# A change to a kernel

A Trainium2 kernel in raw Bass. Each change is traced through the code before it is run; then its result is given, and at the end why.

## The inputs

From the reference program:

~~~python
D_MODEL = 1024
BATCH = 1
SEQ = 256
DEPTH = 4
N_MIXERS = 3
EPS = 1e-6
SB_HEAD_DIM = 64
SB_HEADS = D_MODEL // SB_HEAD_DIM
Q_BLOCK = 128
CHUNK = 128
SG_WIDTH = D_MODEL
SG_GROUPS = 8
SG_HEAD_DIM = SG_WIDTH // SG_GROUPS
SSM_GROUP = 16
SSM_GROUPS = D_MODEL // SSM_GROUP
SSM_STATE = 64
DT_MIN = 1e-3
DT_MAX = 1e-1
D_FF = 2816
CONV_K = 3
N_A = (DEPTH + 2) // 3
N_B = (DEPTH + 1) // 3
N_C = DEPTH // 3
DEPTH_2 = 1
GRID_W = 64
CTX_LEN = 256
ROPE_THETA = 10000.0
V_HEAD_DIM = 128
QK_NOPE_DIM = 128
QK_ROPE_DIM = 64
Q_LORA_RANK = 256
KV_LORA_RANK = 256
MLA_HEADS = D_MODEL // (2 * V_HEAD_DIM)
MLA_WIDTH = MLA_HEADS * V_HEAD_DIM
QK_HEAD_DIM = QK_NOPE_DIM + QK_ROPE_DIM
HGRN_KEY_DIM = 128
HGRN_VAL_DIM = 128
HGRN_HEADS = D_MODEL // (2 * HGRN_VAL_DIM)
HGRN_WIDTH = HGRN_HEADS * HGRN_KEY_DIM
CHUNK_2 = 64
MIX_WIDTH = MLA_WIDTH + HGRN_HEADS * HGRN_VAL_DIM
IN_COLS = sum(IN_SIZES)
D_FF_2 = -(-8 * D_MODEL // (3 * 256)) * 256
_drawn_inputs = setup_inputs
def setup_inputs(seed=0):
    out = dict(first_inputs(seed))
    for name, value in second_inputs(seed + 1).items():
        if name != "x":
            out[name + "_2"] = value
    return out
def setup_inputs(seed=0):
    import zlib
    import numpy as np
    out = dict(_drawn_inputs(seed))
    spreads = {}
    factors = {'sg_norm_g': 2.915,
     'ssm_lam_re': 8.0,
     'ssm_log_dt': 2.725,
     'ssm_b_re': 3.581,
     'ssm_b_im': 3.573,
     'ssm_c_re': 3.613,
     'ssm_c_im': 3.474,
     'ffn_conv_b': 4.426,
     'ctx_2': 4.007,
     'g_norm_mix_2': 3.686,
     'g_norm_ffn_2': 3.736,
     'g_q_norm_2': 8.0,
     'w_uq_2': 2.977,
     'g_kv_norm_2': 8.0,
     'lb_fwd_2': 7.446,
     'lb_bwd_2': 8.0,
     'g_hgrn_norm_2': 8.0}
    for name, (base, spread) in spreads.items():
        noise = np.random.default_rng([zlib.crc32(name.encode()), seed]).standard_normal(out[name].shape)
        drawn = base * np.exp(spread * noise) if base else spread * noise
        out[name] = __import__('jax').numpy.asarray(drawn.astype(out[name].dtype))
    for name, factor in factors.items():
        out[name] = (out[name] * factor).astype(out[name].dtype)
    return out
~~~

## The kernel

This version passes the check below. Parts that the changes do not touch are left out, as marked.

~~~python
from contextlib import ExitStack
import numpy as np
import concourse.bass as bass
from concourse import mybir
F32 = mybir.dt.float32
R32 = mybir.dt.float32r
BF16 = mybir.dt.bfloat16
ALU = mybir.AluOpType
ACT = mybir.ActivationFunctionType
AX = mybir.AxisListType
P = 128
T = 256
D = 1024
KT = D // P
EPS = 1e-6
UNIT = 2048
RING = 3
# ... lines 18 to 23 left out
STARTS = [sum(n for _, n in PLAN[:i]) for i in range(len(PLAN) + 1)]
UNITS = STARTS[-1]
MODS = (STARTS[7], 8), (STARTS[14], 16)
# ... lines 27 to 32 left out
    return s
# ... lines 34 to 40 stand in the diff
def vector_columns():
    at, n = {}, 0
# ... lines 43 to 47 left out
        at[name] = n
        n += k
    return at, n
VC, NVEC = vector_columns()
GAINS = VC["sg_norm_g"]
CI, CNU, CNO, CON, CMK, CTR, CRT, CTB, CRO = 0, 128, 256, 384, 512, 640, 768, 832, 896
NCST = 960
QHEADS = 4
NOPE, ROPE = 128, 64
CH = 64
# ... lines 58 to 68 left out
        self.acc = 0
# ... lines 70 to 74 left out
def program(nc, wst, vec, cst, xin, sgw, sgb, sbc, ctxin, ropes, out):
    with ExitStack() as ctx:
# ... lines 77 to 80 left out
        raw = sb("raw", [P, RING, UNIT])
        whi = sb("whi", [P, RING, UNIT], R32)
        wlo = sb("wlo", [P, RING, UNIT], R32)
        XH = sb("XH", [P, KT, 2 * T], R32)
        XL = sb("XL", [P, KT, 2 * T], R32)
        HH = sb("HH", [P, 2, T], R32)
        HL = sb("HL", [P, 2, T], R32)
        XT = sb("XT", [P, KT, T])
        AR = sb("AR", [P, 20480])
        VEC = sb("VEC", [P, NVEC])
        CST = sb("CST", [P, NCST])
# ... lines 92 to 94 left out
        MODV = sb("MODV", [P, 6 * KT, 2])
        MODG = sb("MODG", [P, 2, KT, 2])
        SM = sb("SM", [P, 512])
        PS = ctx.enter_context(nc.psum_tensor("PS", [P, 8, 512], F32))
        def ar(off, *shape):
            n = int(np.prod(shape))
            v = AR[:, off:off + n]
            if len(shape) == 2:
                return v.rearrange("p (a b) -> p a b", b=shape[1])
            if len(shape) == 3:
                return v.rearrange("p (a b c) -> p a b c", b=shape[1], c=shape[2])
            return v
        ident, negU, negones, ones = (CST[:, o:o + P] for o in (CI, CNU, CNO, CON))
        tril = CST[:, CTR:CTR + P]
        rt = CST[:, CRT:CRT + 64]
        def vcol(name, i):
            return VEC[:, VC[name] + i:VC[name] + i + 1]
        SCP = SM[:, 256:512].rearrange("p (k s) -> p k s", s=32)
        MROW = AR[:, 2048:2560], AR[:, 4096:4608], AR[:, 4096:4608]
        UA = ar(0, 2, 2, T)
        DG = AR[:, 1024:1280]
        SQ = ar(2048, KT, T)
# ... lines 117 to 122 left out
        B0 = 6144
        XN = ar(B0, KT, T)
        RMSC, RCOL = SM[:, 248:250], SM[:, 250:252]
# ... lines 126 to 138 left out
        TC = ar(B0 + 12288, 32, 64)
        TS = ar(B0 + 10240, 32, 64)
        MG = ar(B0 + 4096, 32, 64)
# ... lines 142 to 159 stand in the diff
        DT = VEC[:, VC["log_dt"]:VC["log_dt"] + 32]
        AR64, AI64, JRE, JIM, JA, JB, JC, JD = (SM[:, 32 * i:32 * i + 32] for i in range(8))
        V2 = ar(0, 4, 512)
        KN = ar(2048, QHEADS, 512)
# ... lines 164 to 166 left out
        QN = ar(6144, QHEADS, T)
# ... lines 168 to 171 left out
        HQ = ar(18432, 4, T)
        HG = ar(19456, 4, T)
# ... lines 174 to 186 left out
        ATS = ar(2048, 2, 2, 256)
# ... lines 188 to 192 left out
        LBM, LBS, LBV, OML = (SM[:, 48 + 8 * i:56 + 8 * i].rearrange("p (d h) -> p d h", d=2) for i in range(4))
        EL = [SM[:, 80 + 16 * d:96 + 16 * d].rearrange("p (h c) -> p h c", c=4) for d in range(2)]
        names = ["const_in", "vec_in", "x_in", "sg_in", "s5_in", "w_hi", "w_lo", "w_used", "pp_taken",
                 "sq_ready", "norm_sum", "rms_ready", "rstd_ready", "xn_ready", "op_hi", "op_lo", "conv0",
                 "conv1", "silu_ready", "hid_ready", "hh_ready", "hl_ready", "x_in2", "gain_in", "square", "square_sum", "col_sum", "rmsc_ready",
# ... lines 198 to 205 stand in the diff
                 "roped", "mla_s", "mla_mx", "mla_p", "mla_pn", "mla_t", "mla_pt", "mla_o", "mla_om", "lb_d",
# ... lines 207 to 209 left out
        S = {n: sem(n) for n in names}
        w_loaded = [sem(f"w_loaded{i}") for i in range(RING)]
        block = ctx.enter_context(nc.Block())
        @block.sync
        def _(sp):
            sp.dma_start(VEC[:, 0:GAINS], vec[:, 0:GAINS]).then_inc(S["gain_in"], 16)
            sp.dma_start(XT[:, 0:4, :], xin[:, 0:4, :]).then_inc(S["x_in"], 16)
            sp.dma_start(raw[:, 0, :], wst[0]).then_inc(w_loaded[0], 16)
# ... lines 218 to 222 left out
            def load(u0, j, it=None):
# ... lines 224 to 232 left out
                src = wst[u] if it is None else wst[bass.ds(u + step, 1)].squeeze(0)
# ... lines 234 to 253 left out
        def _(act):
# ... lines 255 to 262 left out
            def ahead(u):
                while t.s < limit(u) and t.s <= split_index(u) + 2:
                    split_hi(t.s)
                    t.s += 1
# ... lines 267 to 425 left out
            def gating(i):
# ... lines 427 to 447 left out
                for n in range(4):
                    act.wait_ge(S["gy_ready"], n + 1)
                    act.activation(XH[:, 2 * n:2 * n + 2, T:2 * T], GU[:, 2 * n:2 * n + 2, :], ACT.Copy)\
                        .then_inc(S["op_hi"], 1)
# ... lines 452 to 455 left out
            def silu_c(n):
                act.wait_ge(S["scp_nil"], n)
                act.activation(SCP[:, :, 0:2], VEC[:, VC["c"]:VC["c"] + 2 * KT].rearrange("p (k s) -> p k s", s=2),
                               ACT.Silu).then_inc(S["silu_c"], 1)
            def sines():
# ... lines 461 to 480 stand in the diff
                        ahead(t.u)
                        used(t.u)
                        act.activation(SG[:, j % 2, :], PS[:, 4 + t.pp % 2, T:2 * T], ACT.Sigmoid)\
                            .then_inc(S["glu_sig"], 1)
                        t.u += 1
                        t.pp += 1
                    act.wait_ge(S["glu_mul"], 2 * mp + 2)
# ... lines 488 to 644 left out
        def _(dve):
            t = Tally()
            def split_lo(s, it=None):
                u, r = unit_of(s), s % RING
                step = 0 if it is None else it
                dve.wait_ge(S["w_hi"], s + 1 + RING * step)
                dve.tensor_tensor(wlo[:, r, :], raw[:, u % RING, :], whi[:, r, :].bitcast(F32), ALU.subtract)\
                    .then_inc(S["w_lo"], 1)
            def ahead(u):
                while t.s < limit(u) and t.s <= split_index(u) + 2:
                    split_lo(t.s)
                    t.s += 1
            def used(u):
                dve.wait_ge(S["w_used"], u + 1)
            def low(dst, src, hi, n):
                dve.wait_ge(S["op_hi"], n)
                dve.tensor_tensor(dst, src, hi.bitcast(F32), ALU.subtract).then_inc(S["op_lo"], 1)
# ... lines 662 to 687 left out
            def scales():
# ... lines 689 to 692 left out
                for c in range(2):
                    ins = dve.tensor_scalar(DG[:, c * P:(c + 1) * P], ident, RCOL[:, c:c + 1], None, ALU.mult)
# ... lines 695 to 712 left out
            def modulation_rows(n, bank):
                if n:
                    dve.wait_ge(S["mod_sum"], n)
# ... lines 716 to 725 stand in the diff
                name = ("g_mix", "g_ffn")[i]
                g = VEC[:, VC[name]:VC[name] + KT].unsqueeze(2).broadcast_to([P, KT, 2])
                dve.scalar_tensor_tensor(MODG[:, i], sc, 1.0, g, ALU.add, ALU.mult).then_inc(S["mod_gain"], 1)
# ... lines 729 to 743 left out
            def ffn(layer, conv=True, aside=None, then=None):
                u0, q0, up0, hid0 = t.u, t.pp, t.up, t.hid
                def take(j, it=None):
                    k = 0 if it is None else it
                    u = u0 + 2 + 3 * (j // 2 - 1) + j % 2 if j >= 2 else u0 + j
                    bank = PS[:, 4 + (q0 + j) % 2, :].rearrange("p (a b) -> p a b", a=2)
# ... lines 750 to 752 left out
                def up(j, it=None):
                    k = 0 if it is None else it
                    bank = PS[:, 4 + (q0 + j) % 2, :].rearrange("p (a b) -> p a b", a=2)
                    if conv:
                        dve.wait_ge(S["conv0"], up0 + j + 1 + 2 * k)
                        for back in (1, 2):
                            for i in range(2):
# ... lines 760 to 762 left out
                                ins = dve.scalar_tensor_tensor(y, UA[:, j % 2, i, 0:T - back], w, y, ALU.mult, ALU.add)
# ... lines 764 to 864 left out
            def angles(n):
                big = 12582912.0
                if n == 0:
                    dve.wait_ge(S["s5_dt"], 1)
                    link(dve.tensor_scalar(PH, DT, 1.0 / (2 * np.pi), None, ALU.mult))
                    link(dve.tensor_tensor(PH, PH, LI, ALU.mult))
# ... lines 871 to 877 stand in the diff
                if n in (0, 2):
                    link(dve.tensor_scalar(PHN, PHT, big, None, ALU.add))
                else:
                    dve.scalar_tensor_tensor((TS, TC)[n // 2], PHN, big, PHT, ALU.subtract, ALU.subtract)\
                        .then_inc(S["s5_angle"], 1)
                    dve.wait_ge(S["s5_angle"], n // 2 + 1)
            def gating(i):
# ... lines 885 to 914 left out
                for n in range(4):
# ... lines 916 to 921 left out
                    dve.tensor_tensor(gu, gu, GS[:, 2 * n:2 * n + 2, :], ALU.mult).then_inc(S["gy_ready"], 1)
# ... lines 923 to 929 left out
            def link(ins):
# ... lines 931 to 986 stand in the diff
                        link(ins)
                    dve.tensor_tensor_scan(wk[1], mg, wk[0], 0.0, ALU.mult, ALU.add)
# ... lines 989 to 1031 stand in the diff
                    if j == 1:
# ... lines 1033 to 1035 left out
                    dve.wait_ge(S["glu_sig"], j + 1)
# ... lines 1037 to 1039 left out
                    dve.tensor_tensor(XT[:, j, :], XT[:, j, :], CA[:, j % 2, 0, :], ALU.add)\
                        .then_inc(S["glu_mul"], 1)
# ... lines 1042 to 1277 left out
        def _(pe):
# ... lines 1279 to 1286 left out
            def x(k, a=0, b=T):
                return XH[:, k, a:b], XL[:, k, a:b]
# ... lines 1289 to 1297 stand in the diff
                pe.wait_ge(S["mod_rows"], n + 1)
                rows = ident.rearrange("p (q r) -> p q r", r=32)[:, :, 0:2]
# ... lines 1300 to 1314 left out
            def features(first=False, per=1, at=0, scales=None):
                b = fresh_bank()
                slot = unit_ready(t.u)
                for m in range(2):
                    for k in range(KT):
                        operand(first and m == 0, k, per)
                        mm = product(PS[:, b, m * T:(m + 1) * T], w(slot, k * 256 + m * P, k * 256 + m * P + P),
                                     x(k, at, at + T), k == 0, k == KT - 1)
                        scale_sums(scales, m, k)
                mm.then_inc(S["w_used"], 1)
                t.u += 1
# ... lines 1326 to 1484 left out
            def last_mixer():
# ... lines 1486 to 1624 left out
                for i in range(4):
# ... lines 1626 to 1646 left out
                    for d in range(2):
                        c = 3 - i if d else i
                        r = slice(64 * (c % 2), 64 * (c % 2) + 64)
                        tok = slice(CH * c, CH * c + CH)
# ... lines 1651 to 1671 left out
                for part in range(2):
                    for n in range(2):
# ... lines 1674 to 1677 left out
                        for k in range(4 * part, 4 * part + 4):
                            if part and n == 0 and k % 2 == 0:
                                pe.wait_ge(S["op_lo"], t.op + k // 2)
# ... lines 1681 to 1683 left out
                        if part:
                            mm.then_inc(S["w_used"], 1)
# ... lines 1686 to 1689 left out
                features()
                sums(1)
# ... lines 1692 to 1753 stand in the diff
                t.op += 4
# ... lines 1755 to 1772 left out
        def _(pool):
            links = [0]
            def link(ins):
                links[0] += 1
                ins.then_inc(S["s5_step"], 1)
                pool.wait_ge(S["s5_step"], links[0])
            def discretize():
                pool.wait_ge(S["col_sum"], 4)
                def b64(v):
                    return v.unsqueeze(2).broadcast_to([P, 32, 64])
                def b16(v):
                    return v.unsqueeze(2).broadcast_to([P, 32, 16])
                pool.wait_ge(S["s5_dt"], 1)
                pool.wait_ge(S["s5_den"], 1)
# ... lines 1787 to 1792 left out
                link(pool.tensor_tensor(E5, E5, Z5, ALU.mult))
                for _ in range(8):
# ... lines 1795 to 1801 stand in the diff
                bre, bim, cre, cim = (SBC[:, :, 16 * i:16 * i + 16] for i in range(4))
                for g in range(2):
                    r = slice(64 * g, 64 * g + 64)
# ... lines 1805 to 1819 stand in the diff
                link(pool.tensor_tensor(T0, T0, T1, ALU.add))
                link(pool.tensor_tensor(CFR, T0, DEN, ALU.mult))
                link(pool.tensor_tensor(T0, MAG, LI, ALU.mult))
# ... lines 1823 to 1840 stand in the diff
                    ins = pool.tensor_tensor(SQ[:, 0:2, :], SQ[:, 0:2, :], SQ[:, 2 * mp:2 * mp + 2, :], ALU.add)
                    if mp < 3:
                        link(ins)
                ins.then_inc(S["square_sum"], 1)
            for n in range(4):
# ... lines 1846 to 1865 stand in the diff
    k, n = w.shape
    return w.reshape(k // P, P, n // 256, 256).transpose(2, 1, 0, 3).reshape(n // 256, P, -1)
def unit_ffn(w_a, w_g, w_down):
    both = np.stack([w_a.reshape(D, FT, P), w_g.reshape(D, FT, P)], axis=2).reshape(D, FT * 2 * P)
    up, down = unit_pairs(both), w_down.reshape(FT // 2, 2, P, D).transpose(0, 2, 1, 3).reshape(FT // 2, P, -1)
    order = [up[0:2]]
# ... lines 1872 to 1876 left out
def kernel(**inputs):
# ... lines 1878 to 1882 left out
    ffn = [unit_ffn(a["ffn_w_up"][i][:, :FF], a["ffn_w_up"][i][:, FF:], a["ffn_w_down"][i]) for i in range(4)]
# ... lines 1884 to 1890 stand in the diff
              unit_pairs(a["sb_w_qkv"][1]), unit_pairs(a["sb_w_o"][1]), ffn[3]]
    win, wuq, wukv = a["w_in_2"][0], a["w_uq_2"][0], a["w_ukv_2"][0]
    col = lambda i, n: unit_pairs(win[:, i:i + n])
    rows = lambda w: w.reshape(-1, P, w.shape[1]).transpose(1, 0, 2).reshape(P, -1)
# ... lines 1895 to 1903 left out
    cw, cb = a["ffn_conv_w"], a["ffn_conv_b"]
    taps = _np.concatenate([cw, cb[:, None]], axis=1).reshape(4, 4, 2, FT, P)
    taps = taps.transpose(4, 0, 3, 2, 1).reshape(P, -1)
    lb = lambda v: v.reshape(2, 4, P).transpose(2, 1, 0).reshape(P, 8)
    order = _np.array([4 * (2 * qd + kk) + 2 * j + e for qd in range(4) for j in range(2)
                       for kk in range(2) for e in range(2)])
    pairs = lambda v: v.reshape(32, P)[order].T
    vec = _np.concatenate([
        fm(a["norm_g"].reshape(-1)), fm(a["final_norm_g"]), fm(a["sg_norm_g"][0]), fm(a["ssm_d"][0]), taps,
        fm(a["b_mod_2"][0]), fm(a["g_norm_mix_2"][0]), fm(a["g_norm_ffn_2"][0]), fm(a["g_q_norm_2"][0]),
        fm(a["g_kv_norm_2"][0]), lb(a["lb_fwd_2"]), lb(a["lb_bwd_2"]), fm(a["g_hgrn_norm_2"][0]),
# ... lines 1915 to 1925 left out
    row, colm = _np.arange(T) // 64, _np.arange(T) % 64
# ... lines 1927 to 1934 left out
        swap], axis=1).astype(_np.float32)
    arrays = {
        "wst": stream, "vec": vec, "cst": cst,
        "x_in": a["x"][0].T.reshape(KT, P, T).transpose(1, 0, 2),
        "sgw": a["sg_w_s"][0].transpose(2, 0, 1),
        "sgb": _np.broadcast_to(a["sg_b"][0], (P, 8, P)),
        "sbc": _np.concatenate([a["ssm_b_re"][0].reshape(32, P, 16), a["ssm_b_im"][0].reshape(32, P, 16),
                                a["ssm_c_re"][0].transpose(0, 2, 1).reshape(32, P, 16),
                                a["ssm_c_im"][0].transpose(0, 2, 1).reshape(32, P, 16)], axis=2)[order].transpose(1, 0, 2),
        "ctxin": a["ctx_2"][0].T.reshape(KT, P, T).transpose(1, 0, 2),
        "ropes": ropes,
    }
    nc = _bacc.Bacc("TRN2", target_bir_lowering=False, num_devices=1)
# ... lines 1948 to 1955 left out
~~~

## The check

Each version is built for the chip and then run in the instruction-level simulator with its race detector on. The run must end, and the outputs must be finite and agree with the reference within bounds. A version can fail by a data race, a semaphore race, a deadlock, NaN or inf, wrong values, a read of memory that it has not written, or a refusal by the build. The simulator fills memory that was never written with NaN and refuses most reads of bytes that still belong to an earlier tile. The race detector takes semaphore waits and drains, with what follows from them, as order. Queue order serves between TensorE's matmuls and transposes, except in the row-tile case below; on another engine it does not order a compute instruction's write after an earlier compute instruction's read, whatever the distance. It also counts as data races, when nothing orders them, two engines on one PSUM bank and 32-partition quadrant, reads included; two matmuls from different row tiles of one tiling mode into one bank and quadrant; and two Pool instructions in which different Q7 cores both read or both write the same 16 partitions, the cores being counted from each operand's start partition. A wait on an engine's compute instruction covers its earlier compute instructions. Most reads of SBUF or PSUM bytes last written under another tensor's name are refused, padding included.

## Change 1, to the kernel above

~~~diff
--- before.py
+++ after.py
@@ -34,7 +34,7 @@
 def is_mod(u):
     return any(m <= u < m + n for m, n in MODS)
 def step5(s):
-    return 2 * (s // 8) + s % 2, s // 2 % 4
+    return s % 2, s // 2
 def quarters(d):
     first, second, whole = slice(0, CH // 2), slice(CH // 2, CH), slice(0, CH)
     return ((first, whole), (second, second)) if d == 0 else ((first, first), (second, whole))
@@ -142,18 +142,21 @@
         U5 = ar(B0 + 6144, KT, T)
         CRE = ar(B0 + 8192, 32, 32)
         CIM = ar(B0 + 9216, 32, 32)
-        BRE = ar(B0, KT, 2, P)
-        BIM = ar(B0 + 2048, KT, 2, P)
+        BX = [[ar(B0 + 2048 * (1 - ph) + 1024 * ri, KT, P) for ri in range(2)] for ph in range(2)]
+        C2RE, C2IM = ar(4096, 32, 32), ar(5120, 32, 32)
+        C2D = [ar(B0 + 7168 + 512 * i, 32, 16) for i in range(2)]
         SBC = ar(B0 + 2048, 32, 64)
         PHT = ar(4096, 32, 64)
         PHN = ar(2048, 32, 64)
-        XBR, XBI = ar(4096, 32, 32), ar(5120, 32, 32)
-        BT = [ar(B0 + 512 * i, 32, 16) for i in range(4)]
-        W5 = [[AR[:, 2048 * a + 512 * i:2048 * a + 512 * i + 512] for i in range(4)] for a in range(3)]
+        K0T = VEC[:, VC["conv"]:VC["conv"] + 256].rearrange("p (k n) -> p k n", n=32)
+        XB = [[ar(o + 1024 * ri, 32, 32) for ri in range(2)] for o in (B0, 4096)]
+        X1T = ar(0, 32, 32)
+        BT = ar(B0 + 6656, 32, 16)
+        W5 = [[AR[:, 2048 * a + 512 * i:2048 * a + 512 * i + 512] for i in range(4)] for a in range(2)]
         def s5(i):
             return AR[:, B0 + 6144 + 32 * i:B0 + 6176 + 32 * i]
-        Z5, E5, MAG, ARE, AIM, CFR, CFI, T0, T1, AER, AEI = (s5(i) for i in range(11))
-        PH, NN = SM[:, 8:40], SM[:, 40:72]
+        Z5, E5, MAG, CFR, CFI, T0, T1, AER, AEI, MAG2, A2R, A2I = (s5(i) for i in range(12))
+        PH, NN, SIN1, COS1, PH2, ARE, AIM = (SM[:, 8 + 32 * i:40 + 32 * i] for i in range(7))
         DEN, DENI = (MODV[:, 16 * i:16 * i + 16, :].rearrange("p a b -> p (a b)") for i in range(2))
         LR = VEC[:, VC["lam_re"]:VC["lam_re"] + 32]
         LI = VEC[:, VC["lam_im"]:VC["lam_im"] + 32]
@@ -198,8 +201,8 @@
                  "rcol_ready", "diag_ready", "row_sum", "rstd_row", "conv2", "gu_ready", "y_out", "acc_taken", "acc_ready", "setup",
                  "zc_ready", "ex_ready", "ln_ready", "sp_ready", "wb_ready", "sc_ready", "c_ready", "o_ready",
                  "gss_ready", "grms_ready", "grstd_ready", "gvn_ready", "mix_ready", "gs_ready", "gtril",
-                 "gy_ready", "glu_sig", "glu_mul", "link", "s5_step", "s5_dt", "s5_den", "s5_bt", "s5_moved",
-                 "s5_clear", "s5_angle", "s5_table", "s5_xb", "s5_turned", "s5_b", "bu_ready", "bu_mult",
+                 "gy_ready", "glu_sig", "glu_mul", "link", "s5_step", "s5_dt", "s5_den", "s5_bt", "s5_set", "s5_c2", "s5_k0",
+                 "s5_angle", "s5_table", "s5_xb", "s5_turned", "s5_b", "bu_ready", "bu_mult",
                  "v_ready", "scan_ready", "rot_ready", "x5_ready", "jump", "jump_parts", "y5_ready", "y5_sum",
                  "gelu5", "silu_c", "scp_nil", "mod_rows", "mod_sum", "mod_vec", "ctx_in", "mod_gain",
                  "normed", "wide_taken", "csq", "csum", "crms", "crinv", "cnormed", "kv_part", "q_out", "rot",
@@ -461,20 +464,37 @@
                 for i, tab in enumerate((TS, TC)):
                     act.wait_ge(S["s5_angle"], i + 1)
                     act.activation(tab, tab, ACT.Sin, scale=-6.283185).then_inc(S["s5_table"], 1)
+                act.activation(SIN1, PH, ACT.Sin, scale=6.283185).then_inc(S["s5_table"], 1)
+                act.activation(COS1, COS1, ACT.Sin, scale=-6.283185).then_inc(S["s5_table"], 1)
+            def turned(ph):
+                if ph == 0:
+                    act.wait_ge(S["s5_set"], 1)
+                act.wait_ge(S["s5_turned"], ph + 1)
+                for ri in range(2):
+                    act.activation(BX[ph][ri], PS[:, 2 * ri:2 * ri + 2, :].rearrange("p a (k n) -> p (a k) n", n=P),
+                                   ACT.Copy).then_inc(S["s5_b"], 1)
             def state_space(i):
                 scales()
                 for n in range(4):
                     ahead(t.u)
                     t.u += 1
                     t.pp += 1
+                    if n == 1:
+                        turned(0)
+                act.wait_ge(S["s5_k0"], 1)
+                turned(1)
+                act.activation(K0T, PS[:, 7, 0:256].rearrange("p (k n) -> p k n", n=32), ACT.Copy)\
+                    .then_inc(S["s5_b"], 1)
                 silu_c(1)
                 t.u += MODS[0][1]
-                for c in range(4):
-                    act.wait_ge(S["y5_sum"], c + 1)
-                    y = U5[:, :, 64 * c:64 * c + 64]
+                for b in range(4):
+                    act.wait_ge(S["y5_sum"], b + 1)
+                    y = U5[:, 2 * b:2 * b + 2, :]
                     act.activation(y, y, ACT.Gelu_apprx_tanh).then_inc(S["gelu5"], 1)
-                    act.wait_ge(S["gelu5"], c + 1)
-                    act.activation(XH[:, :, T + 64 * c:T + 64 * c + 64], y, ACT.Copy).then_inc(S["op_hi"], 1)
+                    act.wait_ge(S["gelu5"], b + 1)
+                    act.activation(XH[:, 2 * b:2 * b + 2, T:2 * T], y, ACT.Copy).then_inc(S["op_hi"], 1)
+                    if b == 2:
+                        ahead(t.u)
                 t.op += 4
                 def ready(mp):
                     for j in (2 * mp, 2 * mp + 1):
@@ -716,10 +736,9 @@
                 dve.tensor_copy(MROW[n], PS[:, bank, :]).then_inc(S["mod_rows"], 1)
             def modulated(n, bank):
                 dve.wait_ge(S["mod_sum"], n + 1)
-                dve.tensor_tensor(MODV[:, 16 * n:16 * n + 16, :].rearrange("p (q c) r -> p q c r", c=4),
-                                  PS[:, bank, 0:32].rearrange("p (c q r) -> p q c r", q=4, r=2),
+                dve.tensor_tensor(MODV[:, 16 * n:16 * n + 16, :], PS[:, bank, 0:32].rearrange("p (m r) -> p m r", r=2),
                                   VEC[:, VC["b_mod"] + 16 * n:VC["b_mod"] + 16 * n + 16]
-                                  .rearrange("p (q c) -> p q c", c=4).unsqueeze(3).broadcast_to([P, 4, 4, 2]),
+                                  .unsqueeze(2).broadcast_to([P, 16, 2]),
                                   ALU.add).then_inc(S["mod_vec"], 1)
             def modulated_gain(i):
                 sc = MODV[:, (3 * i + 1) * KT:(3 * i + 2) * KT, :]
@@ -871,7 +890,14 @@
                     link(dve.tensor_scalar(NN, PH, big, None, ALU.add))
                     link(dve.tensor_scalar(NN, NN, big, None, ALU.subtract))
                     link(dve.tensor_tensor(PH, PH, NN, ALU.subtract))
-                    link(dve.tensor_tensor(PHT, PH.unsqueeze(2).broadcast_to([P, 32, 64]),
+                    link(dve.tensor_scalar(COS1, PH, 0.25, None, ALU.add))
+                    link(dve.tensor_scalar(NN, COS1, big, None, ALU.add))
+                    link(dve.scalar_tensor_tensor(COS1, NN, big, COS1, ALU.subtract, ALU.subtract))
+                    link(dve.tensor_scalar(PH2, PH, 2.0, None, ALU.mult))
+                    link(dve.tensor_scalar(NN, PH2, big, None, ALU.add))
+                    link(dve.tensor_scalar(NN, NN, big, None, ALU.subtract))
+                    link(dve.tensor_tensor(PH2, PH2, NN, ALU.subtract))
+                    link(dve.tensor_tensor(PHT, PH2.unsqueeze(2).broadcast_to([P, 32, 64]),
                                            rt.unsqueeze(1).broadcast_to([P, 32, 64]), ALU.mult))
                 if n == 2:
                     link(dve.tensor_scalar(PHT, PHT, 0.25, None, ALU.add))
@@ -931,56 +957,47 @@
                 links[0] += 1
                 ins.then_inc(S["link"], 1)
                 dve.wait_ge(S["link"], links[0])
-            def turned():
-                dve.wait_ge(S["s5_turned"], 1)
-                dve.wait_ge(S["s5_clear"], 1)
-                for i, b in enumerate((BRE, BIM)):
-                    for q in range(4):
-                        r = slice(32 * q, 32 * q + 32)
-                        dve.tensor_copy(b[r, :, q % 2, :],
-                                        PS[r, 2 * i:2 * i + 2, :].rearrange("p a (k n) -> p (a k) n", n=P))\
-                            .then_inc(S["s5_b"], 1)
             def state_space(i):
                 scales()
-                dve.wait_ge(S["s5_bt"], 4)
+                dve.wait_ge(S["s5_set"], 1)
                 dve.tensor_copy(AR64, AER)
                 link(dve.tensor_copy(AI64, AEI))
-                link(dve.memset(SM[:, 64:128], 0.0))
                 for n in range(4):
                     ahead(t.u)
+                    if n == 2:
+                        dve.wait_ge(S["s5_c2"], 4)
                     scaled(U5[:, 2 * n:2 * n + 2, :])
-                    if n == 2:
-                        turned()
                 dve.wait_ge(S["pp_taken"], t.pp)
                 dve.memset(SCP, 0.0).then_inc(S["scp_nil"], 1)
                 t.u += MODS[0][1]
                 def tables(s):
                     _, qd = step5(s)
                     return (AR[:, B0 + o + 512 * qd:B0 + o + 512 * qd + 512] for o in (12288, 10240, 4096))
-                def jumps(s):
-                    return 2 * (s + 1 if s < 8 else 9 + (s - 8) // 2)
                 def pairs(v):
                     return v.rearrange("p (a b) -> p a b", a=8)
                 def products(s):
-                    wk = W5[s % 3]
+                    wk = W5[s % 2]
                     tc, ts, _ = tables(s)
                     dve.wait_ge(S["bu_ready"], s // 2 + 1)
-                    if s >= 3:
-                        dve.wait_ge(S["y5_ready"], s - 2)
+                    if s >= 2:
+                        dve.wait_ge(S["y5_ready"], s - 1)
                     tok = slice(64 * (s % 2), 64 * (s % 2) + 64)
                     re, im = (PS[:, b:b + 2, :].rearrange("p a (n t) -> p (a n) t", t=128)[:, :, tok] for b in (0, 2))
                     dve.tensor_tensor(pairs(wk[0]), re, pairs(tc), ALU.mult)
                     dve.tensor_tensor(pairs(wk[1]), im, pairs(ts), ALU.mult)
                     dve.tensor_tensor(pairs(wk[2]), im, pairs(tc), ALU.mult)
                     dve.tensor_tensor(pairs(wk[3]), re, pairs(ts), ALU.mult).then_inc(S["bu_mult"], 1)
+                    dve.wait_ge(S["bu_mult"], s + 1)
+                    dve.tensor_tensor(wk[0], wk[0], wk[1], ALU.add)
+                    dve.tensor_tensor(wk[2], wk[2], wk[3], ALU.subtract).then_inc(S["v_ready"], 1)
+                    dve.wait_ge(S["v_ready"], s + 1)
                 def scans(s):
-                    wk = W5[s % 3]
+                    wk = W5[s % 2]
                     tc, ts, mg = tables(s)
                     c, qd = step5(s)
                     c8 = slice(8 * qd, 8 * qd + 8)
-                    dve.wait_ge(S["v_ready"], s + 1)
                     if c:
-                        dve.wait_ge(S["jump"], jumps(s - 1 if c % 2 else s - 7))
+                        dve.wait_ge(S["jump"], 2 * qd + 2)
                         for v, j in ((wk[0], JRE), (wk[2], JIM)):
                             v0 = v.rearrange("p (a b) -> p a b", b=64)[:, :, 0]
                             ins = dve.tensor_tensor(v0, v0, j[:, c8], ALU.add)
@@ -989,43 +1006,40 @@
                     dve.tensor_tensor_scan(wk[3], mg, wk[2], 0.0, ALU.mult, ALU.add)\
                         .then_inc(S["scan_ready"], 1)
                     dve.wait_ge(S["scan_ready"], s + 1)
-                    dve.tensor_tensor(wk[0], wk[1], tc, ALU.mult)
-                    dve.scalar_tensor_tensor(wk[2], wk[3], -1.0, ts, ALU.mult, ALU.mult)\
-                        .then_inc(S["rot_ready"], 1)
-                    if c < 3:
+                    if c == 0:
                         zr, zi = (v.rearrange("p (a b) -> p a b", b=64)[:, :, 63] for v in (wk[1], wk[3]))
                         for o, x, y in ((JA, AR64, zr), (JB, AI64, zi), (JC, AR64, zi), (JD, AI64, zr)):
                             ins = dve.tensor_tensor(o[:, c8], x[:, c8], y, ALU.mult)
                         ins.then_inc(S["jump_parts"], 1)
-                        dve.wait_ge(S["jump_parts"], jumps(s) // 2)
+                    dve.tensor_tensor(wk[0], wk[1], tc, ALU.mult)
+                    dve.scalar_tensor_tensor(wk[2], wk[3], -1.0, ts, ALU.mult, ALU.mult)\
+                        .then_inc(S["rot_ready"], 1)
+                    if c == 0:
+                        dve.wait_ge(S["jump_parts"], qd + 1)
                         dve.tensor_tensor(JRE[:, c8], JA[:, c8], JB[:, c8], ALU.subtract).then_inc(S["jump"], 1)
                         dve.tensor_tensor(JIM[:, c8], JC[:, c8], JD[:, c8], ALU.add).then_inc(S["jump"], 1)
-                def outputs(c):
-                    tok = slice(64 * c, 64 * c + 64)
-                    dve.wait_ge(S["y5_ready"], 8 * (c // 2) + 7 + c % 2)
-                    for k in range(KT):
-                        ins = dve.scalar_tensor_tensor(U5[:, k, tok], U5[:, k, tok], vcol("ssm_d", k),
-                                                       PS[:, 4 + c % 2, 64 * k:64 * k + 64], ALU.mult, ALU.add)
+                def outputs(b):
+                    dve.wait_ge(S["y5_ready"], 2 * b + 2)
+                    for kk in range(2):
+                        u5 = U5[:, 2 * b + kk, :].rearrange("p (c e) -> p c e", e=2)
+                        y5 = PS[:, 4 + b % 2, kk * T:(kk + 1) * T].rearrange("p (e c) -> p c e", e=2)
+                        ins = dve.scalar_tensor_tensor(u5, u5, vcol("ssm_d", 2 * b + kk), y5, ALU.mult, ALU.add)
                     ins.then_inc(S["y5_sum"], 1)
-                def lows(c):
-                    tok, o = slice(64 * c, 64 * c + 64), slice(T + 64 * c, T + 64 * c + 64)
-                    low(XL[:, :, o], U5[:, :, tok], XH[:, :, o], t.op + c + 1)
-                for b in range(8):
-                    for s in (2 * b, 2 * b + 1):
-                        products(s)
-                    for s in (2 * b, 2 * b + 1):
-                        scans(s)
-                        if b == 4:
-                            outputs(s % 2)
-                        if b == 5:
-                            lows(s % 2)
-                outputs(2)
+                def lows(b):
+                    low(XL[:, 2 * b:2 * b + 2, T:2 * T], U5[:, 2 * b:2 * b + 2, :], XH[:, 2 * b:2 * b + 2, T:2 * T],
+                        t.op + b + 1)
+                for s in range(8):
+                    products(s)
+                    scans(s)
+                    if s >= 2:
+                        (lows if s % 2 else outputs)(s // 2 - 1)
+                split_lo(t.s)
+                t.s += 1
                 outputs(3)
-                lows(2)
+                dve.wait_ge(S["w_used"], sum(MODS[0]))
+                modulation_rows(0, 7)
                 lows(3)
                 t.op += 4
-                dve.wait_ge(S["w_used"], sum(MODS[0]))
-                modulation_rows(0, 7)
                 ahead(t.u)
                 for j in range(KT):
                     ahead(t.u)
@@ -1289,9 +1303,10 @@
             def modulation(g, bank):
                 pe.wait_ge(w_loaded[t.u % RING], 16 * (t.u // RING + 1))
                 for k in range(KT):
-                    mm = pe.matmul(PS[32 * (g // 2):32 * (g // 2) + 32, bank, (g % 2) * 256:(g % 2) * 256 + 256],
-                                   SCP[:, k, :], raw[:, t.u % RING, k * 256:(k + 1) * 256],
-                                   start=(k == 0), stop=(k == KT - 1))
+                    for j in range(4):
+                        c = k * 256 + 64 * j
+                        mm = pe.matmul(PS[32 * j:32 * j + 32, bank, 64 * g:64 * g + 64], SCP[:, k, :],
+                                       raw[:, t.u % RING, c:c + 64], start=(k == 0), stop=(k == KT - 1))
                 mm.then_inc(S["w_used"], 1)
                 t.u += 1
             def modulation_turned(n, bank):
@@ -1692,62 +1707,95 @@
                 features()
                 sums(2)
                 sums(3)
-            def turn():
-                pe.wait_ge(S["s5_xb"], 4)
-                pe.wait_ge(S["acc_taken"], t.acc)
-                for i, xb in enumerate((XBR, XBI)):
+            def turn(ph):
+                if ph == 0:
+                    pe.wait_ge(S["s5_set"], 1)
+                    pe.wait_ge(S["acc_taken"], t.acc)
+                else:
+                    pe.wait_ge(S["s5_b"], 2)
+                    pe.wait_ge(S["s5_xb"], 1)
+                for ri, xb in enumerate(XB[ph]):
                     for k in range(KT):
                         for j in range(2):
                             pos = 8 * (k // 2) + 4 * j + 2 * (k % 2)
-                            src = xb[:, pos:pos + 2, :].rearrange("p r n -> p (r n)")
-                            mm = pe.matmul(PS[64 * j:64 * j + 64, 2 * i + k // 4, (k % 4) * P:(k % 4 + 1) * P],
-                                           src, ident, start=True, stop=True)
+                            mm = pe.matmul(PS[64 * j:64 * j + 64, 2 * ri + k // 4, (k % 4) * P:(k % 4 + 1) * P],
+                                           xb[:, pos:pos + 2, :].rearrange("p r n -> p (r n)"), ident, start=True, stop=True)
                 mm.then_inc(S["s5_turned"], 1)
+            def direct():
+                for k in range(KT):
+                    for q in range(4):
+                        pos = 8 * (k // 2) + 4 * (q // 2) + 2 * (k % 2) + q % 2
+                        for ri, cm in enumerate((CRE, CIM)):
+                            mm = pe.matmul(PS[32 * q:32 * q + 32, 7, 32 * k:32 * k + 32],
+                                           XB[0][ri][:, pos, :], cm[:, pos, :],
+                                           start=(ri == 0), stop=(ri == 1))
+                mm.then_inc(S["s5_k0"], 1)
             def state_space():
                 for n in range(4):
                     features(n == 0, scales=n)
+                    if n == 0:
+                        turn(0)
                     if n == 1:
-                        turn()
+                        direct()
+                    if n == 2:
+                        turn(1)
                 t.op += KT
-                pe.wait_ge(S["s5_b"], 8)
+                pe.wait_ge(S["s5_b"], 5)
                 pe.wait_ge(S["pp_taken"], t.pp)
-                for b in range(9):
-                    if b < 8:
-                        c, qd = step5(2 * b)
-                        if b:
-                            pe.wait_ge(S["bu_mult"], 2 * b)
-                        for j in range(2):
-                            rows = slice(64 * j, 64 * j + 64)
-                            for kk in range(2):
-                                k = 2 * qd + kk
-                                for e in range(2):
+                def place(q):
+                    return q // 2, q % 2
+                def inputs(b):
+                    if b:
+                        pe.wait_ge(S["bu_mult"], 2 * b)
+                    for kk in range(2):
+                        k = 2 * b + kk
+                        for ris in ((0, 0, 1, 1), (1, 1, 0, 0)):
+                            for ph in range(2):
+                                for q, ri in zip((0, 2, 1, 3), ris):
+                                    j, e = place(q)
+                                    rows = slice(32 * q, 32 * q + 32)
                                     o = (2 * kk + e) * 128
-                                    for ri, bm in ((0, BRE), (2, BIM)):
-                                        mm = pe.matmul(PS[:, ri + j, o:o + 128], bm[rows, k, e, :],
-                                                       U5[rows, k, 64 * c:64 * c + 128], start=True, stop=True)
-                        mm.then_inc(S["bu_ready"], 1)
-                    for s in (2 * b - 2, 2 * b - 1) if b else ():
-                        (c, qd), wk = step5(s), W5[s % 3]
-                        pe.wait_ge(S["rot_ready"], s + 1)
-                        pe.wait_ge(S["x5_ready"], s + 1)
-                        if c >= 2 and qd == 0:
-                            pe.wait_ge(S["y5_sum"], c - 1)
-                        for pos in range(8):
-                            k, q = 2 * qd + (pos // 2) % 2, 2 * (pos // 4) + pos % 2
-                            dst = PS[32 * q:32 * q + 32, 4 + c % 2, 64 * k:64 * k + 64]
-                            col = slice(64 * pos, 64 * pos + 64)
-                            for i, (cm, x5) in enumerate(((CRE, 0), (CRE, 2), (CIM, 1), (CIM, 3))):
-                                mm = pe.matmul(dst, cm[:, 8 * qd + pos, :], wk[x5][:, col], start=(i == 0),
-                                               stop=(i == 3))
-                        mm.then_inc(S["y5_ready"], 1)
-                    if b < 8:
-                        if b == 0:
-                            pe.wait_ge(S["silu_c"], 1)
-                        modulation(b, 7)
-                for c in range(4):
-                    pe.wait_ge(S["op_lo"], t.op + c + 1)
+                                    mm = pe.matmul(PS[:, 2 * ri + j, o:o + 128], BX[1 - ph][ri][rows, k, :],
+                                                   U5[rows, k, ph:T:2], start=(ph == 0), stop=(ph == 1),
+                                                   skip_group_check=True)
+                    mm.then_inc(S["bu_ready"], 1)
+                def outputs(s):
+                    c, b = step5(s)
+                    wk = W5[s % 2]
+                    bank = PS[:, 4 + b % 2, :]
+                    kw = dict(skip_group_check=True)
+                    if c == 0:
+                        if b >= 2:
+                            pe.wait_ge(S["y5_sum"], b - 1)
+                        for kk in range(2):
+                            for q in range(4):
+                                r = slice(32 * q, 32 * q + 32)
+                                pe.matmul(bank[r, kk * T:kk * T + P], K0T[r, 2 * b + kk, :], U5[r, 2 * b + kk, 0:T:2],
+                                          start=True, stop=False, **kw)
+                    pe.wait_ge(S["rot_ready"], s + 1)
+                    pe.wait_ge(S["x5_ready"], s + 1)
+                    n = 64 - c
+                    for kk in range(2):
+                        for i, (cm, cn, x5) in enumerate(((CRE, C2RE, 0), (CRE, C2RE, 2), (CIM, C2IM, 1), (CIM, C2IM, 3))):
+                            for own in (True, False):
+                                for q in range(4):
+                                    j, e = place(q)
+                                    pos = 4 * j + 2 * kk + e
+                                    o = kk * T + (P + 64 * c if own else 64 * c + 1)
+                                    w = 64 if own else n
+                                    mm = pe.matmul(bank[32 * q:32 * q + 32, o:o + w], (cm if own else cn)[:, 8 * b + pos, :],
+                                                   wk[x5][:, 64 * pos:64 * pos + w], start=own and i == 0, stop=(i == 3), **kw)
+                    mm.then_inc(S["y5_ready"], 1)
+                pe.wait_ge(S["s5_c2"], 4)
+                inputs(0)
+                pe.wait_ge(S["silu_c"], 1)
+                for s in range(8):
+                    if s % 2 and s < 7:
+                        inputs(s // 2 + 1)
+                    modulation(s, 7)
+                    outputs(s)
                 for mp in range(4):
-                    features(at=T)
+                    features(mp == 0, 2, T)
                     if mp == 0:
                         modulation_turned(0, 7)
                     features(at=T)
@@ -1795,7 +1843,8 @@
                     link(pool.tensor_scalar(T0, E5, 2.0, None, ALU.add))
                     link(pool.tensor_tensor(E5, E5, T0, ALU.mult))
                 link(pool.tensor_scalar(MAG, E5, 1.0, None, ALU.add))
-                link(pool.tensor_copy(MG, b64(MAG)))
+                link(pool.tensor_tensor(MAG2, MAG, MAG, ALU.mult))
+                link(pool.tensor_copy(MG, b64(MAG2)))
                 link(pool.memset(MG[:, :, 0:1], 0.0))
                 pool.wait_ge(S["s5_in"], 16)
                 link(pool.memset(AR[:, B0 + 8192:B0 + 10240], 0.0))
@@ -1805,15 +1854,20 @@
                     h = slice(16 * g, 16 * g + 16)
                     pool.tensor_copy(CRE[r, :, h], cre[r])
                     link(pool.tensor_scalar(CIM[r, :, h], cim[r], -1.0, None, ALU.mult))
-                pool.wait_ge(S["s5_table"], 2)
-                link(pool.tensor_tensor(ARE, MAG, TC[:, :, 1], ALU.mult))
-                link(pool.tensor_tensor(AIM, MAG, TS[:, :, 1], ALU.mult))
-                link(pool.tensor_tensor(T0, ARE, TC[:, :, 63], ALU.mult))
-                link(pool.tensor_tensor(T1, AIM, TS[:, :, 63], ALU.mult))
-                link(pool.tensor_tensor(AER, T0, T1, ALU.subtract))
-                link(pool.tensor_tensor(T0, ARE, TS[:, :, 63], ALU.mult))
-                link(pool.tensor_tensor(T1, AIM, TC[:, :, 63], ALU.mult))
-                link(pool.tensor_tensor(AEI, T0, T1, ALU.add))
+                pool.wait_ge(S["s5_table"], 4)
+                link(pool.tensor_tensor(ARE, MAG, COS1, ALU.mult))
+                link(pool.tensor_tensor(AIM, MAG, SIN1, ALU.mult))
+                link(pool.tensor_tensor(A2R, MAG2, TC[:, :, 1], ALU.mult))
+                link(pool.tensor_tensor(A2I, MAG2, TS[:, :, 1], ALU.mult))
+                def complex_product(o, i, x, y):
+                    (o0, o1), (x0, x1), (y0, y1) = (o, i), x, y
+                    link(pool.tensor_tensor(T0, x0, y0, ALU.mult))
+                    link(pool.tensor_tensor(T1, x1, y1, ALU.mult))
+                    link(pool.tensor_tensor(o0, T0, T1, ALU.subtract))
+                    link(pool.tensor_tensor(T0, x0, y1, ALU.mult))
+                    link(pool.tensor_tensor(T1, x1, y0, ALU.mult))
+                    link(pool.tensor_tensor(o1, T0, T1, ALU.add))
+                complex_product(AER, AEI, (A2R, A2I), (TC[:, :, 63], TS[:, :, 63]))
                 link(pool.tensor_scalar(MAG, ARE, -1.0, None, ALU.add))
                 link(pool.tensor_tensor(T0, MAG, LR, ALU.mult))
                 link(pool.tensor_tensor(T1, AIM, LI, ALU.mult))
@@ -1823,18 +1877,46 @@
                 link(pool.tensor_tensor(T1, AIM, LR, ALU.mult))
                 link(pool.tensor_tensor(T0, T1, T0, ALU.subtract))
                 link(pool.tensor_tensor(CFI, T0, DEN, ALU.mult))
-                for i, (cf, b) in enumerate(((CFR, bre), (CFI, bim), (CFR, bim), (CFI, bre))):
-                    pool.tensor_tensor(BT[i], b16(cf), b, ALU.mult).then_inc(S["s5_bt"], 1)
-                pool.wait_ge(S["s5_bt"], 4)
+                halves = [(slice(64 * g, 64 * g + 64), slice(16 * g, 16 * g + 16)) for g in range(2)]
+                link(pool.memset(AR[:, B0:B0 + 2048], 0.0))
+                for xb, (c0, v0), (c1, v1), op in ((XB[0][0], (CFR, bre), (CFI, bim), ALU.subtract),
+                                                   (XB[0][1], (CFR, bim), (CFI, bre), ALU.add)):
+                    for r, h in halves:
+                        ins = pool.tensor_tensor(xb[r, :, h], b16(c0)[r], v0[r], ALU.mult)
+                    link(ins)
+                    link(pool.tensor_tensor(BT, b16(c1), v1, ALU.mult))
+                    for r, h in halves:
+                        ins = pool.tensor_tensor(xb[r, :, h], xb[r, :, h], BT[r], op)
+                    link(ins)
+                for o, c0, c1, op in ((C2D[0], ARE, AIM, ALU.subtract), (C2D[1], AIM, ARE, ALU.add)):
+                    pool.tensor_tensor(o, b16(c0), cre, ALU.mult)
+                    link(pool.tensor_tensor(BT, b16(c1), cim, ALU.mult))
+                    ins = pool.tensor_tensor(o, o, BT, op)
+                    if op == ALU.subtract:
+                        link(ins)
+                ins.then_inc(S["s5_set"], 1)
+                pool.wait_ge(S["s5_set"], 1)
+            def first_inputs():
+                def b32(v):
+                    return v.unsqueeze(2).broadcast_to([P, 32, 32])
                 pool.wait_ge(S["acc_taken"], 8)
+                (x0, x1), (y0, y1) = XB
+                for y, (c0, c1), op in ((y0, (ARE, AIM), ALU.subtract), (y1, (AIM, ARE), ALU.add)):
+                    pool.tensor_tensor(y, b32(c0), x0, ALU.mult)
+                    link(pool.tensor_tensor(X1T, b32(c1), x1, ALU.mult))
+                    ins = pool.tensor_tensor(y, y, X1T, op)
+                    if op == ALU.subtract:
+                        link(ins)
+                ins.then_inc(S["s5_xb"], 1)
+                pool.wait_ge(S["s5_xb"], 1)
+            def shifted_outputs():
+                pool.wait_ge(S["s5_turned"], 2)
                 link(pool.memset(AR[:, 4096:6144], 0.0))
                 for g in range(2):
                     r = slice(64 * g, 64 * g + 64)
                     h = slice(16 * g, 16 * g + 16)
-                    pool.tensor_tensor(XBR[r, :, h], BT[0][r], BT[1][r], ALU.subtract).then_inc(S["s5_xb"], 1)
-                    pool.tensor_tensor(XBI[r, :, h], BT[2][r], BT[3][r], ALU.add).then_inc(S["s5_xb"], 1)
-                pool.wait_ge(S["s5_xb"], 4)
-                pool.memset(AR[:, B0:B0 + 4096], 0.0).then_inc(S["s5_clear"], 1)
+                    pool.tensor_copy(C2RE[r, :, h], C2D[0][r]).then_inc(S["s5_c2"], 1)
+                    pool.tensor_scalar(C2IM[r, :, h], C2D[1][r], -1.0, None, ALU.mult).then_inc(S["s5_c2"], 1)
             def square_sums(n):
                 for mp in range(1, 4):
                     pool.wait_ge(S["square"], 4 * n + mp + 1)
@@ -1846,20 +1928,14 @@
                 square_sums(n)
             discretize()
             square_sums(4)
-            for b in range(8):
-                for s in (2 * b, 2 * b + 1):
-                    wk = W5[s % 3]
-                    pool.wait_ge(S["bu_mult"], s + 1)
-                    pool.tensor_tensor(wk[0], wk[0], wk[1], ALU.add)
-                    pool.tensor_tensor(wk[2], wk[2], wk[3], ALU.subtract).then_inc(S["v_ready"], 1)
-                for s in (2 * b, 2 * b + 1):
-                    (c, qd), wk = step5(s), W5[s % 3]
-                    tc, ts = (AR[:, B0 + o + 512 * qd:B0 + o + 512 * qd + 512] for o in (12288, 10240))
-                    pool.wait_ge(S["rot_ready"], s + 1)
-                    if c < 3:
-                        pool.wait_ge(S["jump_parts"], s + 1 if s < 8 else 9 + (s - 8) // 2)
-                    pool.tensor_tensor(wk[1], wk[1], ts, ALU.mult)
-                    pool.tensor_tensor(wk[3], wk[3], tc, ALU.mult).then_inc(S["x5_ready"], 1)
+            first_inputs()
+            shifted_outputs()
+            for s in range(8):
+                (c, qd), wk = step5(s), W5[s % 2]
+                tc, ts = (AR[:, B0 + o + 512 * qd:B0 + o + 512 * qd + 512] for o in (12288, 10240))
+                pool.wait_ge(S["rot_ready"], s + 1)
+                pool.tensor_tensor(wk[1], wk[1], ts, ALU.mult)
+                pool.tensor_tensor(wk[3], wk[3], tc, ALU.mult).then_inc(S["x5_ready"], 1)
             for n in range(5, 8):
                 square_sums(n)
 def unit_pairs(w, pairs=None):
@@ -1884,7 +1960,7 @@
     glu = _np.stack([a["ssm_w_glu"][0][:, :D].reshape(D, KT, P), a["ssm_w_glu"][0][:, D:].reshape(D, KT, P)],
                     axis=2).reshape(D, 2 * D)
     sg = a["sg_w_in"][0]
-    mod = unit_pairs(a["w_mod_2"][0])
+    mod = unit_pairs(a["w_mod_2"][0].reshape(D, 12, 4, 2, 64).transpose(0, 1, 3, 2, 4).reshape(D, 6 * D))
     stream = [unit_pairs(a["sb_w_qkv"][0]), unit_pairs(a["sb_w_o"][0]), ffn[0],
               unit_pairs(sg[:, D:]), unit_pairs(sg[:, :D]), unit_pairs(a["sg_w_o"][0]), ffn[1],
               unit_pairs(a["ssm_w_in"][0]), mod[:MODS[0][1]], unit_pairs(glu), ffn[2],
~~~

### Trace

1. Hunks in diff order.
 - `step5`: now c = s%2, qd = s//2, over 8 steps.
 - AR aliases: `BX`, `C2RE/C2IM`, `C2D`, `K0T` (in VEC), `XB`, `X1T` and `BT`. `W5` goes to two buffers, and SM holds more vectors.
 - Semaphores: `s5_set`, `s5_c2` and `s5_k0` in; `s5_moved` and `s5_clear` out.
 - ACT: SIN1/COS1, `turned(ph)` evacuating banks 0-3, K0T from bank 7, Gelu by feature block.
 - DVE: `modulated` layout, angles with PH2, products/scans/outputs over 8 steps, rows copied before `lows(3)`.
 - PE: `modulation` in four column tiles of bank 7, `turn(ph)`, `direct`, `inputs(b)`, `outputs(s)`.
 - Pool: MAG2, A2, XB[0], C2D, `first_inputs`, `shifted_outputs`, x5 loop.
 - Host: column order of w_mod.

2. AR spans, with B0 = 6144. W5 covers 0-4095, C2 covers 4096-6143, BX[1] covers 6144-8191, BX[0] covers 8192-10239. U5 covers 12288-14335, C covers 14336-16383. C2D starts at B0+7168 = 13312 and ends at 14335, inside U5's last two blocks n=2,3; BT (12800-13311) lies in block 1, and the Z5 scalars (12288-12671) lie in block 0. Does U5 block 0 overwrite AER? DVE waits `s5_set` and links the copies of AER and AEI before `scaled`. Does block 2 overwrite C2D? `if n == 2: dve.wait_ge(S["s5_c2"], 4)` closes it. ARE and AIM, read later by `first_inputs`, are SM[168:232], below RMSC at 248 and SCP at 256.

3. BX[0] lands on SBC (8192-10239). ACT waits `s5_set`, after Pool's last read of cre/cim. BX[1] lands on XB[0]. Its readers are `turn(0)`, `direct` and `first_inputs`. ACT waits `s5_k0` and `s5_turned` 2, and `turn(1)` waits `s5_xb`. Closed.

4. XB[1] at 4096 is read by `turn(1)`, then cleared after `pool.wait_ge(S["s5_turned"], 2)`. C2 is filled by four increments; PE waits `s5_c2` 4. Two `s5_b` increments per phase plus one for K0T make 5, which matches `pe.wait_ge(S["s5_b"], 5)`. `turn(1)` waits `s5_b` 2 before rewriting banks 0-3.

5. Main loop, does it cycle? `inputs(0)` gives `bu_ready` 1. DVE does products(0) and scans(0); PE `outputs(0)` waits `rot_ready` 1 and `x5_ready` 1. Next, `inputs(1)` waits `bu_mult` 2, met by products(1), which needs only `bu_ready` 1. products(2) waits `y5_ready` 1 and `bu_ready` 2, both issued earlier. DVE `outputs(0)` after scans(2) waits `y5_ready` 2, given by PE s=1. PE outputs(4) waits `y5_sum` 1. At the end, s=6 does outputs(2), s=7 lows(2), then outputs(3) on `y5_ready` 8. No cycle.
 W5: products(s) reuses buffer s%2 after `y5_ready` s-1, which covers step s-2. Closed.

6. JRE for the next c: at c=0, `jump` rises by 2 per qd, and c=1 waits 2qd+2. `jump_parts` is qd+1. zr and zi are read before `rot_ready`, which releases Pool's overwrite of wk[1] and wk[3]. The wait on an engine's compute instruction covers its earlier compute ones. Closed.

7. `modulation`: SCP[:, k, :] has K=128, M=32, written at quadrant 32j. Four groups are open together, but in four different quadrants. The Trainium skill's page "PSUM — Partial Sum Buffer" keeps such groups independent. All use full-height rows, so there is no row-tile conflict. `direct` closes each ri pair before opening the next in its quadrant.

8. `inputs(b)`: operands are `BX[1 - ph][ri][rows, k, :]` and `U5[rows, k, ph:T:2]`, with `rows = slice(32 * q, 32 * q + 32)`. So K is 32 and the row tile is q. The output `PS[:, 2 * ri + j, o:o + 128]` covers all four quadrants of bank 2ri+q//2. First trip, b=0, kk=0, ris (0,0,1,1), each phase:
 - q0 ri0: bank 0, columns 0-127.
 - q2 ri0: bank 1, columns 0-127.
 - q1 ri1: bank 2, columns 128-255.
 - q3 ri1: bank 3, columns 128-255.
 With ris (1,1,0,0): q0 to bank 2 columns 0-127, q2 to bank 3, q1 to bank 0 columns 128-255, q3 to bank 1.
 Accumulation closes here, since each group's ph 0 and ph 1 finish before another start in its bank.

9. Is bank 2 shared across row tiles without order? At the end of the first half's ph=1 the queue holds q1→bank 2, q3→bank 3, then q0→bank 2. Row tile 32 and row tile 0, the same 32-row mode, write one bank and all its quadrants. No `wait_ge` stands between them; the only one is `if b: pe.wait_ge(S["bu_mult"], 2 * b)` at entry. The first increment is `mm.then_inc(S["bu_ready"], 1)` after both kk. The PSUM page warns that two writes from different row tiles of one tiling mode into one bank and quadrant raise a collision. Queue order does not serve here. The removed code used rows 64j with bank ri+j, so each row tile kept its own banks; tiles 0 and 32 now both reach banks 0 and 2. Placing another tile's matmul between is no semaphore order. This is a race at b=0 on every schedule under the check's rule.

10. `outputs(s)`, c=0: K0T matmuls write columns kk·256 to +127 with start=True, row tile q into quadrant q only. Then i=0, own=True starts at kk·256+128 in the same bank and quadrant. That start clears the written bits of the whole bank there, the K0T columns included. Next, own=False i=0 writes columns kk·256+1 to +64 with start=False. The bits are clear, so it overwrites K0T's product instead of adding; i=1..3 then accumulate. At c=1 the same start clears again and columns +65 to +127 are overwritten. The direct term survives only in column 0 of each kk. This is a wrong-value fault as well, finite.

11. Remaining: modulation bank 7 is reused after K0T was evacuated by `s5_b` 5. K0T covers the first 256 conv columns of VEC. Layer-major taps put 22·8 = 176 columns per layer (FT = 22), so layers 0 and 1 (352 columns) hold them, and both are finished before the state space. `features(mp == 0, 2, T)` waits per two k on `op_lo`, matching four increments.

12. Two faults stand. The earlier is the row-tile conflict in `inputs(0)`: banks 0-3 take writes from tiles 0/32 and 64/96 with nothing ordering them. It comes before `outputs(0)`, whose cleared written bits would otherwise lose the K0T term and give wrong values. The forecast is a data race, with wrong values behind it.

Verdict before the run: it fails with a data race (chance of passing: 10 in 100).

### Result

The version failed with a data race.

~~~text
PsumBankConflict: PSUM bank conflict (core 0): PE WRITE(PS) and the earlier PE WRITE(PS) both use PSUM bank 2, partitions 0-31, and nothing orders them: the earlier instruction is PE instruction #5037 and engine PE is only synchronized with PE instructions through #5030. PSUM collision: two Tensor Engine matmuls from different row tiles (stationary operands at SBUF partitions 32 and 0, tiling mode 32x128) write the same PSUM bank quadrant (partitions 0-127 and 0-127) without ordering. The PE array runs different row tiles of one tiling mode concurrently; on trn2 this is NRT error 1004 (PSUM_COLLISION) at 4 or more fp32 columns per matmul and silently wrong sums at 1-2 columns.
Prior Instruction I-6507 :  PE Matmult out=[dt.float32@PS_set+1152:[[4096, 128], [1, 128]]] in=[dt.float32@AR_set+667649:[[20480, 32], [2, 128]], dt.float32@AR_set+664576:[[20480, 32], [1, 128]]] start_tensor_calc=False stop_tensor_calc=True tile_size=(32, 128) tile_position=(32, 0) 
Current Instruction I-6509 :  PE Matmult out=[dt.float32@PS_set+1024:[[4096, 128], [1, 128]]] in=[dt.float32@AR_set+12288:[[20480, 32], [2, 128]], dt.float32@AR_set+7168:[[20480, 32], [1, 128]]] start_tensor_calc=True stop_tensor_calc=False tile_size=(32, 128) tile_position=(0, 0) 
~~~

## Trying a fix

Step 9 found this: I-6507 is row tile 32, phase 1, ending its group in bank 2; I-6509 is row tile 0, opening bank 2's other half with nothing between. A repair must put one semaphore wait where tiles exchange banks. Step 10's clearing starts in `outputs` need mending too.

~~~diff
--- before.py
+++ after.py
@@ -203,5 +203,5 @@
                  "gss_ready", "grms_ready", "grstd_ready", "gvn_ready", "mix_ready", "gs_ready", "gtril",
                  "gy_ready", "glu_sig", "glu_mul", "link", "s5_step", "s5_dt", "s5_den", "s5_bt", "s5_set", "s5_c2", "s5_k0",
-                 "s5_angle", "s5_table", "s5_xb", "s5_turned", "s5_b", "bu_ready", "bu_mult",
+                 "s5_angle", "s5_table", "s5_xb", "s5_turned", "s5_b", "bu_ready", "bu_half", "bu_mult",
                  "v_ready", "scan_ready", "rot_ready", "x5_ready", "jump", "jump_parts", "y5_ready", "y5_sum",
                  "gelu5", "silu_c", "scp_nil", "mod_rows", "mod_sum", "mod_vec", "ctx_in", "mod_gain",
@@ -1748,7 +1748,10 @@
                     if b:
                         pe.wait_ge(S["bu_mult"], 2 * b)
-                    for kk in range(2):
-                        k = 2 * b + kk
-                        for ris in ((0, 0, 1, 1), (1, 1, 0, 0)):
+                    for half, ris in enumerate(((0, 0, 1, 1), (1, 1, 0, 0))):
+                        if half:
+                            mm.then_inc(S["bu_half"], 1)
+                            pe.wait_ge(S["bu_half"], b + 1)
+                        for kk in range(2):
+                            k = 2 * b + kk
                             for ph in range(2):
                                 for q, ri in zip((0, 2, 1, 3), ris):
@@ -1772,5 +1775,5 @@
                                 r = slice(32 * q, 32 * q + 32)
                                 pe.matmul(bank[r, kk * T:kk * T + P], K0T[r, 2 * b + kk, :], U5[r, 2 * b + kk, 0:T:2],
-                                          start=True, stop=False, **kw)
+                                          start=(kk == 0), stop=False, **kw)
                     pe.wait_ge(S["rot_ready"], s + 1)
                     pe.wait_ge(S["x5_ready"], s + 1)
@@ -1785,5 +1788,5 @@
                                     w = 64 if own else n
                                     mm = pe.matmul(bank[32 * q:32 * q + 32, o:o + w], (cm if own else cn)[:, 8 * b + pos, :],
-                                                   wk[x5][:, 64 * pos:64 * pos + w], start=own and i == 0, stop=(i == 3), **kw)
+                                                   wk[x5][:, 64 * pos:64 * pos + w], start=False, stop=(i == 3), **kw)
                     mm.then_inc(S["y5_ready"], 1)
                 pe.wait_ge(S["s5_c2"], 4)
~~~

With `kk` inside each half, every row tile keeps one bank per half, and `bu_half` orders the single exchange. Entry to the next `inputs` is ordered through `bu_mult`. In `outputs` only the first K0T matmul of each quadrant clears bits, so later groups overwrite clear columns and add onto K0T's. The new semaphore counts 1 to 4 with no cycle. The risk is a later fault that this race hid, in left-out lines or in rounding. Chance of passing: 77 in 100.

The patched version passed the check.

The pass confirms that one `bu_half` wait with `kk` inside each half orders the reported pair; the patched version was not run on a chip. It cures the fault, giving up overlap between one half's end and the next one's start. The cause's "bank 2's other half" is wrong: I-6509 writes columns 0-127 and I-6507 columns 128-255, a quarter each. "A repair must put one semaphore wait" is too strict: a layout that gives each row tile banks of its own, as before the change, also removes the conflict. No run tested the changed starts in `outputs` alone.

## Why change 1 failed

The rule is in the check and on the Trainium skill's PSUM page: different row tiles of one tiling mode may not write one bank and quadrant unordered. Before the change, row tile 64j wrote banks 0+j and 2+j, so each row tile had its own banks. A chip would be harmed: at 128 fp32 columns, the message and that page give error 1004.

The trace in hindsight. Step 9 decided it and named the pair of tiles in bank 2. Step 10's column arithmetic (+1 to +64, then +65 to +127) recounts correctly, and by the PSUM page's zero region a trn2 chip would lose the K0T term there. As a forecast for this check, "This is a wrong-value fault as well" is not shown: the only failure shown is the race. The patched version removes them, so the chip doubt does not carry over to it. Step 11's `features(mp == 0, 2, T)` claim rested on `operand`, whose lines are left out.

To carry over. When a change splits matmuls into smaller row tiles, list row tile against PSUM bank for every pair of matmuls with no semaphore wait between them, neighbours in the queue or not (I-6507 and I-6509 have one between), across loop boundaries too. For row tiles of one tiling mode, require one row tile per bank and quadrant, or between them a wait that covers the earlier matmul or an explicit drain.
